# A change to a kernel

A Trainium2 kernel in Tile for eight cores. Each change is traced through the code before it is run; then its result is given, and at the end why.

## The inputs

From the reference program:

~~~python
D_MODEL = 1024
BATCH = 1
SEQ = 256
DEPTH = 2
GRID_W = 64
CTX_LEN = 256
N_MIXERS = 2
RET_HEADS = 4
RET_QK_DIM = D_MODEL // RET_HEADS
RET_V_DIM = 2 * D_MODEL // RET_HEADS
RET_CHUNK = 128
NAT_HEAD_DIM = 32
NAT_HEADS = D_MODEL // NAT_HEAD_DIM
NAT_WIN_ROWS = 8
NAT_WIN_COLS = 16
MLP_HIDDEN = 4 * D_MODEL
ROPE_BASE = 10000.0
LN_EPS = 1e-5
DN_ALPHA = (2.0 * DEPTH) ** 0.25
DN_BETA = (8.0 * DEPTH) ** -0.25
N_RET_LAYERS = (DEPTH + 1) // 2
N_NAT_LAYERS = DEPTH // 2
kernel_name = 'hybrid_retention_natten_dit'
_drawn_inputs = setup_float32
def setup_float32(seed: int = 0) -> dict:
    key = jax.random.key(0)
    ks = jax.random.split(key, 17)
    f32 = jnp.float32
    def nrm(k, shape, scale):
        return jax.random.normal(k, shape, f32) * scale
    qk_w = RET_HEADS * RET_QK_DIM
    v_w = RET_HEADS * RET_V_DIM
    base_decay = jnp.log(-jnp.log(1.0 - 2.0 ** (-5.0 - jnp.arange(RET_HEADS, dtype=f32))))
    return {
        'x': nrm(ks[0], (BATCH, SEQ, D_MODEL), 1.0),
        'c': nrm(ks[1], (BATCH, D_MODEL), 1.0),
        'ctx': nrm(ks[2], (BATCH, CTX_LEN, D_MODEL), 1.0),
        'c_ctx': nrm(ks[3], (D_MODEL,), 1.0),
        'ada_w': nrm(ks[4], (DEPTH, D_MODEL, 6 * D_MODEL), 0.5 * D_MODEL ** -0.5),
        'ada_b': nrm(ks[5], (DEPTH, 6 * D_MODEL), 0.02),
        'ret_w_in': nrm(ks[6], (N_RET_LAYERS, D_MODEL, 2 * qk_w + 2 * v_w), D_MODEL ** -0.5),
        'ret_w_o': nrm(ks[7], (N_RET_LAYERS, v_w, D_MODEL), DN_BETA * v_w ** -0.5),
        'ret_decay': base_decay + nrm(ks[8], (N_RET_LAYERS, 2, RET_HEADS), 0.1),
        'nat_w_in': nrm(ks[9], (N_NAT_LAYERS, D_MODEL, 3 * D_MODEL), D_MODEL ** -0.5),
        'nat_w_o': nrm(ks[10], (N_NAT_LAYERS, D_MODEL, D_MODEL), DN_BETA * D_MODEL ** -0.5),
        'nat_rpb': nrm(ks[11], (N_NAT_LAYERS, NAT_HEADS, 2 * NAT_WIN_ROWS - 1, 2 * NAT_WIN_COLS - 1), 0.1),
        'mlp_w1': nrm(ks[12], (DEPTH, D_MODEL, MLP_HIDDEN), D_MODEL ** -0.5),
        'mlp_w2': nrm(ks[13], (DEPTH, MLP_HIDDEN, D_MODEL), DN_BETA * MLP_HIDDEN ** -0.5),
        'ln_g': 1.0 + nrm(ks[14], (DEPTH, 2, D_MODEL), 0.02),
        'ln_b': nrm(ks[15], (DEPTH, 2, D_MODEL), 0.02),
    }
def setup_float32(seed=0):
    import zlib
    import numpy as np
    out = dict(_drawn_inputs(seed))
    spreads = {}
    factors = {'ada_b': 3.274, 'nat_rpb': 64.0}
    for name, (base, spread) in spreads.items():
        noise = np.random.default_rng([zlib.crc32(name.encode()), seed]).standard_normal(out[name].shape)
        drawn = base * np.exp(spread * noise) if base else spread * noise
        out[name] = jnp.asarray(drawn.astype(out[name].dtype))
    for name, factor in factors.items():
        out[name] = (out[name] * factor).astype(out[name].dtype)
    return out
def setup_inputs():
    return {k: jnp.asarray(v).astype(jnp.bfloat16) for k, v in setup_float32(0).items()}
~~~

## The kernel

This version passes the check below. Parts that the changes do not touch are left out, as marked.

~~~python
import numpy as np
import ml_dtypes
from concourse import mybir, bass
from concourse.libnrt import PhysicalAddress
BF = mybir.dt.bfloat16
F32 = mybir.dt.float32
ALU = mybir.AluOpType
ACT = mybir.ActivationFunctionType
AX = mybir.AxisListType
GROUPS = [list(range(8))]
ALPHA = (2.0 * 2) ** 0.25
EPS = 1e-5
# ... lines 13 to 42 left out
def _f32_consts():
# ... lines 44 to 46 left out
    hm = (p[:, None] // 32 == np.arange(4)[None, :]) * (32 ** -0.5)
    return np.concatenate([diff, hm, same * (0.25 / 256.0), ALPHA * np.eye(128)], 1).astype(np.float32)
# ... lines 49 to 55 left out
def kernel(tc, ins, outs):
    import contextlib
    nc = tc.nc
    pid = nc.sync.partition_id()
    pid_a = nc.scalar.partition_id()
    jj = pid % 2
    hh = pid // 2
# ... lines 63 to 67 left out
    with contextlib.ExitStack() as es:
        cst = es.enter_context(tc.sbuf_pool(name="cst", bufs=1))
# ... lines 70 to 76 left out
            return psp.tile(shape, dt, name=nm, tag="bank")
        def after(dma, dep):
            tc.add_manual_dep(dma.ins, dep.ins.name, mybir.DependencyInfo(mybir.DependencyClass.Sync, mybir.DependencyReason.DATA), reason="pace")
            return dma
        V, S_, P_, T_ = nc.vector, nc.scalar, nc.gpsimd, nc.tensor
        wz = cst.tile([128, 512], BF, name="wz")
        V.memset(wz[:], 0.0)
        wbank = wps.tile([128, 512], F32, name="wbank")
# ... lines 85 to 98 stand in the diff
        ab0a = cst.tile([128, 2], BF, name="ab0a")
        S_.dma_start(out=ab0a[:], in_=ins["ada_b"][0][bass.ds(pid_a * 256, 256)].rearrange("(b p) -> p b", p=128))
        cid = cst.tile([128, 128], BF, name="cid")
        S_.dma_start(out=cid[:], in_=bfc[:, 0:128])
        ident = cid[:]
        cb = cst.tile([128, 992], BF, name="cb")
        flip = cb[:, 544:672]
        neg = cb[:, 672:736].unsqueeze(1).broadcast_to([128, 4, 64])
        xown = act.tile([128, 2, 1024], BF, name="xown", tag="t4c")
        nc.sync.dma_start(out=xown[:, 0], in_=ins["x"][0][bass.ds(jj * 128, 128), :])
        nc.sync.dma_start(out=xown[:, 1], in_=ins["ctx"][0][bass.ds(jj * 128, 128), :])
        win = ins["ret_w_in"][0].rearrange("(k p) n -> p k n", p=128)
        wqk = wts.tile([128, 8, 2, 256], BF, name="wqk", tag="wqk")
        def load_wk(i):
            return nc.sync.dma_start(out=wqk[:, 4 * i:4 * i + 4, 1], in_=win[:, 4 * i:4 * i + 4, bass.ds(hh * 256 + 1024, 256)])
        load_wk(0)
        th = cst.tile([128, 2, 8], F32, name="th")
        S_.activation(th[:], cvec[:], ACT.Exp, scale=-1.0)
        V.tensor_scalar(out=th[:], in0=th[:], scalar1=1.0, scalar2=None, op0=ALU.add)
        V.reciprocal(th[:], th[:])
        scv = cst.tile([128, 8, 2], BF, name="scv")
        V.tensor_tensor(out=scv[:].rearrange("p k v -> p v k"), in0=th[:], in1=cvec[:], op=ALU.mult)
        fc = cst.tile([128, 388], F32, name="fc")
        diff, hm, blk, aid = fc[:, 0:128], fc[:, 128:132], fc[:, 132:260], fc[:, 260:388]
        dec = cst.tile([128, 2], BF, name="dec")
        S_.dma_start(out=dec[:], in_=ins["ret_decay"][0].rearrange("a b -> b a").broadcast_to([128, 2]))
        def ada_mm(w, nb):
            ps = bank([128, nb, 2], nm="ps_ada")
            for b in range(nb):
                for k in range(8):
                    T_.matmul(ps[:, b], lhsT=w[:, k, 128 * b:128 * b + 128], rhs=scv[:, k], start=(k == 0), stop=(k == 7))
            return ps
        def ada_send(ps, ab, nb, nm, st):
            mine = cst.tile([128, 2, nb], F32, name=f"mm{nm}")
            ev = V.tensor_tensor(out=mine[:], in0=ps[:].rearrange("p b v -> p v b"), in1=ab.unsqueeze(1).broadcast_to([128, 2, nb]), op=ALU.add)
            full = cst.tile([128, 2, 8, nb], F32, name=f"mf{nm}")
# ... lines 135 to 139 left out
        warm(11)
        ps = ada_mm(aw0a, 2)
# ... lines 142 to 147 left out
        told = cc.remote_sem_update_broadcast(passed).ins
        ij = cst.tile([64, 12, 2, 4, 16], BF, name="ij")
        for j in range(2):
            P_.tensor_copy(ij[:, :, j], ident[0:64, 0:48].rearrange("p (g c) -> p g c", c=4).unsqueeze(3).broadcast_to([64, 12, 4, 16]))
        after(load_wk(1), ev0)
        nc.sync.dma_start(out=wqk[:, :, 0], in_=win[:, :, bass.ds(hh * 256, 256)])
        wv = wts.tile([128, 8, 512], BF, name="wv", tag="wv")
        nc.sync.dma_start(out=wv[:], in_=win[:, :, bass.ds(hh * 512 + 2048, 512)])
        rope = cst.tile([128, 257], F32, name="rope")
        nc.sync.dma_start(out=rope[:], in_=ropec[bass.ds(jj * 128, 128), :])
        nc.sync.dma_start(out=fc[:, 0:132], in_=f32c[:, 0:132])
        wg = wts.tile([128, 8, 512], BF, name="wg", tag="wg")
        nc.sync.dma_start(out=wg[:], in_=win[:, :, bass.ds(hh * 512 + 4096, 512)])
        cosT = rope[:, 0:128].rearrange("p (r f) -> p r f", r=2).unsqueeze(2).broadcast_to([128, 2, 2, 64])
        sinT = rope[:, 128:256].rearrange("p (r f) -> p r f", r=2).unsqueeze(2).broadcast_to([128, 2, 2, 64])
        J = rope[:, 256:257]
        aw0b = wts.tile([128, 8, 512], BF, name="aw0b", tag="aw1")
        ab0b = cst.tile([128, 4], BF, name="ab0b")
        xT = act.tile([128, 2, 8, 128], BF, name="xT", tag="t4a")
        hT0 = act.tile([128, 2, 8, 128], BF, name="hT0", tag="t4b")
        for s in range(2):
            pt = bank([128, 8, 128], BF, nm="ps_xT")
            for k in range(8):
                T_.transpose(pt[:, k], xown[:, s, 128 * k:128 * k + 128], ident)
# ... lines 172 to 177 left out
        S_.dma_start(out=ab0b[:], in_=ins["ada_b"][0][bass.ds(pid_a * 512 + 2048, 512)].rearrange("(b p) -> p b", p=128))
        warm(4)
        op1 = cst.tile([128, 2, 8], F32, name="op1")
        V.tensor_scalar(out=op1[:], in0=mod0[:, :, 8:16], scalar1=1.0, scalar2=None, op0=ALU.add)
# ... lines 182 to 238 left out
        def rope_lat(ps, i):
            pv = ps[:].rearrange("p (r x f) -> p r x f", r=2, x=2)
# ... lines 241 to 243 left out
            first = V.tensor_tensor(out=ra, in0=pv, in1=cosT, op=ALU.mult)
            V.tensor_tensor(out=rb, in0=pv, in1=sinT, op=ALU.mult)
            V.tensor_tensor(out=ov[:, :, 0], in0=ra[:, :, 0], in1=rb[:, :, 1], op=ALU.subtract)
            V.tensor_tensor(out=ov[:, :, 1], in0=ra[:, :, 1], in1=rb[:, :, 0], op=ALU.add)
            return first
        def qk_tr(i, s):
            pt = bank([128, 2, 128], BF, nm="ps_qkT")
            for d in range(2):
                T_.transpose(pt[:, d], qkb[:, s, i, 128 * d:128 * d + 128], ident)
            V.tensor_copy((kT if i else qT)[:, :, s], pt[:])
        psk = proj(0, wqk[:, :, 1], 256)
        ps = proj(1, wqk[:, :, 1], 256)
        S_.activation(qkb[:, 1, 1], ps[:], ACT.Copy)
        psq = proj(0, wqk[:, :, 0], 256)
        ps = proj(1, wqk[:, :, 0], 256)
        S_.copy(qkb[:, 1, 0], ps[:])
        rope_lat(psk, 1)
        rope_lat(psq, 0)
        ps = proj(0, wv[:])
        S_.copy(vv[:, 0], ps[:])
# ... lines 264 to 266 left out
        ps = proj(1, wv[:])
        evkv = V.tensor_copy(vv[:, 1], ps[:])
        for arm in tc.SwitchCoreId([mybir.EngineType.Pool], n=128):
            pa = PhysicalAddress.from_phys(arm.pa.phys ^ 1)
            cc.remote_dma(kvp[:], kv[:], remote_sem=arrived, pid=pa.pnc, routing_id=arm.pa.rid, dma_engine_mask=0xFFFF)
# ... lines 272 to 278 left out
        def silu_gate(ps):
            tg = tmp.tile([128, 512], F32, name="tg")
            S_.activation(tg[:], ps[:], ACT.Exp, scale=-1.0)
            S_.activation(tg[:], tg[:], ACT.Ln, bias=1.0)
            S_.activation(tg[:], tg[:], ACT.Exp, scale=-1.0)
            return tg, ps
        def silu_mul(s, t):
            V.tensor_tensor(out=sg[:, s], in0=t[0][:], in1=t[1][:], op=ALU.mult)
# ... lines 287 to 289 left out
        after(nc.sync.dma_start(out=cb[:, 128:992], in_=bfc[:, 128:992]), evkv)
        nc.sync.dma_start(out=fc[:, 132:388], in_=f32c[:, 132:388])
        xr = act.tile([128, 2, 256], BF, name="xr")
        for s in range(2):
            for j in range(2):
                v = ins[("x", "ctx")[s]][0][bass.ds(pid * 16 + 128 * j, 16), :]
                nc.sync.dma_start(out=xr[64 * j:64 * j + 64, s], in_=v.rearrange("t (c f) -> c t f", c=4))
        wo = wts.tile([128, 4, 1024], BF, name="wo", tag="wo")
        after(nc.sync.dma_start(out=wo[:], in_=ins["ret_w_o"][0].rearrange("(e p) n -> p e n", p=128)), ev0b)
        lng = cst.tile([128, 4, 256], BF, name="lng")
        lnb = cst.tile([128, 4, 256], BF, name="lnb")
        for n in range(4):
            for t_, nm in ((lng, "ln_g"), (lnb, "ln_b")):
                v = ins[nm].rearrange("a b (c f) -> c (a b) f", c=4)
                P_.dma_start(out=t_[0:64, n], in_=v[:, n].unsqueeze(1).broadcast_to([4, 16, 256]))
        for t_ in (lng, lnb):
            P_.dma_start(out=t_[64:128], in_=t_[0:64])
        w1, w2 = [], []
        def load_w1(l, dep=None):
            w = wts.tile([128, 8, 512], BF, name=f"w1_{l}", tag=("w10", "wqk")[l])
            d = nc.sync.dma_start(out=w[:], in_=ins["mlp_w1"][l].rearrange("(k p) n -> p k n", p=128))
            if dep is not None:
                after(d, dep)
            w1.append(w)
        def load_w2(l, dep=None):
            w = wts.tile([128, 4, 1024], BF, name=f"w2_{l}", tag=("w20", "wv")[l])
            d = nc.sync.dma_start(out=w[:], in_=ins["mlp_w2"][l].rearrange("(e p) n -> p e n", p=128))
            if dep is not None:
# ... lines 318 to 327 stand in the diff
            nc.sync.dma_start(out=pad[16 * r:16 * r + 16, 48:79], in_=ins["nat_rpb"][0][:, 7 - r:11 - r, :])
        nc.sync.dma_start(out=pad_dram[:, :], in_=pad[:])
        def mod_rows(l, parts, gates):
            mb = cst.tile([128, 64], BF, name=f"modbf{l}")
            for o, a in parts:
                V.tensor_copy(mb[:, o:o + 16].rearrange("p (n u c) -> p n c u", n=2, u=2), a.rearrange("p (n c u) -> p n c u", n=2, u=2))
            o, a = gates
            V.tensor_copy(mb[:, o:64].rearrange("p (v n i) -> p v n i", n=2, i=8), a)
            return mb
        def mod_rows2(l, mb):
            pt = bank([64, 128], BF, nm="ps_modT")
            T_.transpose(pt[:], mb[:], ident)
            rows = cst.tile([64, 128], BF, name=f"modrows{l}")
            V.tensor_copy(rows[:], pt[:])
            return rows
        def row_pair(rows, x):
            ps = bank([128, 2, 2, 128], nm="ps_rows")
            for n in range(2):
# ... lines 346 to 359 stand in the diff
        def sel_c(c):
            o = 368 + 48 - 16 * c
            return cb[:, o:o + 128]
        class Block:
            def __init__(self, st, *dsts):
                self.ctx = tc.collective(replica_groups=GROUPS, shared_outs=[d[:] for d in dsts], sems=len(dsts), stream=st)
                self.cc = self.ctx.__enter__()
                self.dsts, self.n = dsts, 0
            def send(self, src, out=None, **kw):
                dst, sem = self.dsts[self.n], self.cc.sems[self.n]
                self.n += 1
                i = self.cc.remote_dma_broadcast_einops(dst[:] if out is None else out(dst), src, remote_sem=sem, **kw)
                self.cc.wait_inc(sem, i, acquire=[dst[:]])
                if self.n == len(self.dsts):
                    self.ctx.__exit__(None, None, None)
                return dst
            def a2a(self, src):
                return self.send(src, rearrange="R (S t) f -> S (R t) f", sizes={"S": 8, "t": 16})
            def gather(self, src):
                return self.send(src, out=lambda d: d[:].rearrange("p r j c t -> p r (j c t)"), repeat="R p f -> S p R f")
        def rc_tile(nm, tag):
            return act.tile([128, 1024], BF, name=f"rc{nm}", tag=tag)
        def hT_tile(nm, tag):
            return [act.tile([128, 8, 2, 4, 16], BF, name=f"hT{nm}{u}", tag=f"{tag}{u}") for u in "ab"]
        def rstd_chain(out, var):
            S_.activation(out, var, ACT.Ln, bias=epsc[:])
            S_.activation(out, out, ACT.Exp, scale=-0.5)
        S = act.tile([128, 2, 3, 128], BF, name="S")
        def scores(o, kt):
            ps = bank([128, 3, 128], nm="ps_s")
            for d in range(2):
                T_.matmul(ps[:, 0], lhsT=kt[:, d, 0], rhs=qT[:, d, 0], start=(d == 0), stop=(d == 1))
            for d in range(2):
                T_.matmul(ps[:, 1:3].rearrange("p a b -> p (a b)"), lhsT=kt[:, d, 1], rhs=qT[:, d].rearrange("p a b -> p (a b)"), start=(d == 0), stop=(d == 1))
            V.scalar_tensor_tensor(out=S[:, o, 0:2], in0=ps[:, 0:2], scalar=1.0 / 16.0, in1=msk[:, o], op0=ALU.mult, op1=ALU.mult)
            V.scalar_tensor_tensor(out=S[:, o, 2], in0=ps[:, 2], scalar=1.0 / 16.0, in1=msk[:, o, 0], op0=ALU.mult, op1=ALU.mult)
# ... lines 396 to 398 left out
        xb = Block(1, rc_tile("c0", "rcB0"), *hT_tile("c0", "hTc0"), rc_tile("c1", "rcB1"), *hT_tile("c1", "hTc1"))
        mb0 = mod_rows(0, [(0, mod0b[:, 0, 8:24]), (16, mod0b[:, 1, 8:24])], (32, m0v[:, :, 0::3]))
        class LN:
# ... lines 402 to 405 left out
            def begin(self):
                self.ps = bank([128, 256], nm="ps_red")
                if self.bf:
                    T_.matmul(self.ps[:], lhsT=cb[:, 736:864], rhs=self.ax, start=True, stop=False)
                    T_.matmul(self.ps[:], lhsT=cb[:, 864:992], rhs=self.ax, start=False, stop=False)
                else:
                    T_.matmul(self.ps[:], lhsT=aid, rhs=self.ax, start=True, stop=False)
            def add(self, rc, sel, last):
                for c in range(4):
                    T_.matmul(self.ps[:], lhsT=sel(c), rhs=rc[:, 256 * c:256 * c + 256], start=False, stop=(last and c == 3))
            def s1(self):
                self.mv = [act.tile([128, 1], F32, name=f"mv{self.nm}{i}") for i in range(2)]
                V.tensor_reduce(out=self.mv[0][:], in_=self.ps[:], axis=AX.X, op=ALU.add)
                sq = tmp.tile([128, 256], BF, name="sqs")
                S_.activation(sq[:], self.ps[:], ACT.Square, accum_out=self.mv[1][:])
            def s2(self):
                self.pm = bank([128, 2], nm="ps_st")
                for i in range(2):
                    T_.matmul(self.pm[:, i:i + 1], lhsT=blk, rhs=self.mv[i][:], start=True, stop=True)
            def s3(self):
                tot = act.tile([128, 4], F32, name=f"tot{self.nm}")
                V.tensor_scalar(out=tot[:, 2:3], in0=self.pm[:, 0:1], scalar1=self.pm[:, 0:1], scalar2=self.pm[:, 1:2], op0=ALU.mult, op1=ALU.subtract)
                V.tensor_scalar(out=tot[:, 2:3], in0=tot[:, 2:3], scalar1=-1.0, scalar2=0.0, op0=ALU.mult, op1=ALU.max)
                rstd_chain(tot[:, 3:4], tot[:, 2:3])
                self.tot = tot
            def n1(self, A):
                self.t_ = tmp.tile([128, 256], F32, name="lnt")
# ... lines 433 to 445 left out
            def tr(self):
                self.pt = [bank([128, 128], BF, nm="ps_hT") for u in range(2)]
                for u in range(2):
                    T_.transpose(self.pt[u][:], self.hb[:, 128 * u:128 * u + 128], ident)
            def send(self, block):
                hT = []
                for u in range(2):
                    hs = act.tile([128, 128], BF, name=f"hs{self.nm}{u}")
                    self.ev = V.tensor_copy(hs[:], self.pt[u][:])
                    hT.append(block.gather(hs[:]))
                return hT
        onT, rst, on, omv = [], [], [], []
        def o_stats(s):
# ... lines 459 to 462 left out
            omv.append(mv)
            r_ = act.tile([128, 1], F32, name=f"orstd{s}")
            rstd_chain(r_[:], mv[:, 1:2])
            rst.append(r_)
        def on_mul(s):
            o_ = act.tile([128, 512], BF, name=f"on{s}", tag=f"PT{2 + s}")
            V.scalar_tensor_tensor(out=o_[:], in0=po[s][:], scalar=omv[s][:, 0:1], in1=sg[:, s], op0=ALU.subtract, op1=ALU.mult)
            on.append(o_)
        def on_tr(s):
            pt = bank([128, 4, 128], BF, nm="ps_onT")
            for e4 in range(4):
                T_.transpose(pt[:, e4], on[s][:, 128 * e4:128 * e4 + 128], ident)
            o_ = act.tile([128, 4, 128], BF, name=f"onT{s}", tag=f"PT{s}")
            S_.copy(o_[:], pt[:])
            onT.append(o_)
        def ab(nm, pair, li):
            a_ = cst.tile([128, 256], F32, name=f"A{nm}")
            b_ = cst.tile([128, 256], F32, name=f"B{nm}")
            V.scalar_tensor_tensor(out=a_[:], in0=pair[:, 1], scalar=1.0, in1=lng[:, li], op0=ALU.add, op1=ALU.mult)
            V.scalar_tensor_tensor(out=b_[:], in0=pair[:, 1], scalar=1.0, in1=lnb[:, li], op0=ALU.add, op1=ALU.mult)
            V.tensor_tensor(out=b_[:], in0=b_[:], in1=pair[:, 0], op=ALU.add)
            return a_, b_
        po = []
        def o_mm(s):
# ... lines 487 to 491 left out
            for n, (o, b, v_) in enumerate(seq):
                T_.matmul(ps[:], lhsT=S[:, o, b], rhs=v_, start=(n == 0), stop=(n == len(seq) - 1))
            po.append(ps)
        silu_mul(0, g0)
        gt1, rws = [], []
# ... lines 497 to 499 left out
        psg = proj(1, wg[:], 512, {4: head0, 6: lambda: rws.append(mod_rows2(0, mb0))})
        rows0 = rws[0]
# ... lines 502 to 504 left out
        gt1.append(gate_row(rows0, 32, "g1_0"))
# ... lines 506 to 508 left out
        ys = [act.tile([128, 1024], BF, name=f"ys{s}", tag=f"uT{s}") for s in range(2)]
        def y_mm(s, n, mid=None):
            ps = bank([128, 512], nm="ps_y")
            for e4 in range(4):
                if mid is not None and e4 == 2:
                    mid()
                T_.matmul(ps[:], lhsT=onT[s][:, e4], rhs=wo[:, e4, 512 * n:512 * n + 512], start=(e4 == 0), stop=(e4 == 3))
            return ps
        def y_ev(s, n, ps):
            return V.scalar_tensor_tensor(out=ys[s][:, 512 * n:512 * n + 512], in0=ps[:], scalar=rst[s][:], in1=gt1[s][:, 512 * n:512 * n + 512], op0=ALU.mult, op1=ALU.mult)
        y_ev(0, 0, y_mm(0, 0))
        evy0 = y_ev(0, 1, y_mm(0, 1))
        rcs.append(xb.a2a(ys[0][:]))
# ... lines 522 to 553 stand in the diff
        def fblk(kk):
            return 2 * (kk % 4) + kk // 4
        def mlp1(l, hT, uT, m, mid=None):
            ps = bank([128, 2, 8, 16], nm="ps_u")
            for kk in range(8):
                if mid is not None and kk == 4:
                    mid()
                T_.matmul(ps[:], lhsT=w1[l][:, fblk(kk), 128 * m:128 * m + 128], rhs=rhs_k(hT, kk), start=(kk == 0), stop=(kk == 7))
            return square_relu(ps, uT, m)
        def square_relu(ps, uT, m):
# ... lines 564 to 566 left out
            return V.tensor_tensor(out=uT[:, m].rearrange("p j r t -> p (j r t)"), in0=ru[:], in1=ru[:], op=ALU.mult)
        def mlp1_halves(l, hT, uT, mids):
            ps = [bank([128, 2, 8, 16], nm="ps_u") for m in range(4)]
            for u in range(2):
                for m in range(4):
                    if (u, m) in mids:
                        mids[u, m]()
                    for kk in range(4 * u, 4 * u + 4):
                        T_.matmul(ps[m][:], lhsT=w1[l][:, fblk(kk), 128 * m:128 * m + 128], rhs=rhs_k(hT, kk), start=(kk == 0), stop=(kk == 7))
                    if u == 1:
                        square_relu(ps[m], uT, m)
        def mlp2_mm(l, uT, j, mid=None):
            ps = [bank([128, 512], nm="ps_y2") for n in range(2)]
            for n, ms in ((0, (0, 1, 2)), (1, (0, 1, 2)), (0, (3,)), (1, (3,))) if j == 0 else ((0, (0, 1, 2, 3)), (1, (0, 1, 2, 3))):
                if mid is not None and ms == (3,) and n == 0:
                    mid()
                for m in ms:
                    T_.matmul(ps[n][:], lhsT=uT[:, m, j].rearrange("p r t -> p (r t)"), rhs=w2[l][:, m, 512 * n:512 * n + 512], start=(m == 0), stop=(m == 3))
            return ps
        def mlp2_ev(ps, ys, j, gt):
            for n in range(2):
                ev = V.tensor_tensor(out=ys[:, j, 512 * n:512 * n + 512], in0=ps[n][:], in1=gt[:, 512 * n:512 * n + 512], op=ALU.mult)
            return ev
        def mlp2(l, uT, ys, j, gt):
            return mlp2_ev(mlp2_mm(l, uT, j), ys, j, gt)
        def new_u(nm):
            return act.tile([128, 4, 2, 8, 16], BF, name=f"uT{nm}", tag=f"uT{int(nm) % 2}")
        def new_ys(nm, tag):
            return act.tile([128, 2, 1024], BF, name=f"ysm{nm}", tag=tag)
        uT = [new_u("0"), new_u("1")]
        ysm = [new_ys("m00", "t4b"), new_ys("m01", "t4a")]
        def lc1a():
            lc[1].add(rcs[1], sel_c, True)
            lc[1].s1()
        def lc1():
            lc[1].s2()
# ... lines 603 to 609 stand in the diff
        def load_nw(i, dep=None):
            d = nc.sync.dma_start(out=nw[:, i], in_=nwin[:, :, bass.ds(pid * 128 + 1024 * i, 128)])
            if dep is not None:
                after(d, dep)
        rcm = [[None] * 2, [None] * 2]
        ps0 = mlp2_mm(0, uT[0], 0)
        mlp2_ev(ps0, ysm[0], 0, gt2[0])
        pada = ada_mm(aw1, 6)
        lc[1].tr()
        hT1[1] = lc[1].send(xb)
        mf1 = cst.tile([128, 2, 8, 6], F32, name="mf1")
        xb = Block(0, rc_tile("m00", "rcA0"), mf1, rc_tile("m01", "rcA1"))
        rcm[0][0] = xb.a2a(ysm[0][:, 0])
        mm1 = cst.tile([128, 2, 6], F32, name="mm1")
        V.tensor_tensor(out=mm1[:], in0=pada[:].rearrange("p b v -> p v b"), in1=ab1[:].unsqueeze(1).broadcast_to([128, 2, 6]), op=ALU.add)
        xb.send(mm1[:], repeat="R p v b -> S p v R b")
        ax1[1] = lc[1].resid(0)
        mod1 = mf1[:].rearrange("p v r b -> p v (r b)")
        ev01 = mlp2(0, uT[0], ysm[0], 1, gt2[0])
        rcm[0][1] = xb.a2a(ysm[0][:, 1])
        biasr = act.tile([128, 2, 4, 4, 64], BF, name="biasr", tag="t4e")
        for r in range(4):
            src = bass.AP(pad_dram, r * 16 * 128, [[1, 64], [128, 16], [1, 64]])
            d = nc.sync.dma_start(out=biasr[64 * (r % 2): 64 * (r % 2) + 64, r // 2].rearrange("p h i k -> p (h i) k"), in_=src)
            if r == 0:
                after(d, ev01)
        le = [LN("e0", ax1[0], 0), LN("e1", ax1[1], 1)]
        hT2 = [None] * 2
        mb1 = mod_rows(1, [(0, mod1[:, 0, 0:16]), (16, mod1[:, 1, 0:16]), (32, mod1[:, 0, 24:40])],
                         (48, mod1[:, 0:1].rearrange("p v (n i) -> p v n i", n=6)[:, :, 2::3]))
        evu = mlp1(0, hT1[1], uT[1], 0)
# ... lines 641 to 643 left out
        nc.sync.dma_start(out=nwo[:], in_=ins["nat_w_o"][0])
        mlp1(0, hT1[1], uT[1], 1)
        m2 = []
        mlp1(0, hT1[1], uT[1], 2, lambda: m2.append(mod_rows2(1, mb1)))
        rows1 = m2[0]
        AB1 = [ab("10", row_pair(rows1, 0), 1)]
        le[0].begin()
        for j in range(2):
            le[0].add(rcm[0][j], lambda c, j=j: sel_e(c, j), j == 1)
        le[0].s1()
        def le0():
            le[0].s2()
# ... lines 656 to 662 stand in the diff
        hT2[0] = le[0].send(xb)
        mlp2_ev(pse, ysm[1], 0, gt2[1])
        rcm[1][0] = xb.a2a(ysm[1][:, 0])
        mlp2(0, uT[1], ysm[1], 1, gt2[1])
        rcm[1][1] = xb.a2a(ysm[1][:, 1])
        xe = Block(2, *hT_tile("e1", "hTe1"))
        g1n = gate_row(rows1, 48, "g1n", "g1_0")
        AB1.append(ab("11", row_pair(rows1, 2), 1))
        ax2 = le[0].resid(1)
        P_.tensor_tensor(out=nwo[:], in0=nwo[:], in1=g1n[:], op=ALU.mult)
        kN = act.tile([128, 2, 256], BF, name="kN")
        vN = act.tile([128, 4, 128], BF, name="vN")
        qz = act.tile([128, 4, 256], BF, name="qz", tag="qz")
        def nat_proj(i, s):
            ps = bank([128, 2, 8, 16], nm="ps_nat")
            for kk in range(8):
                T_.matmul(ps[:], lhsT=nw[:, i, fblk(kk)], rhs=rhs_k(hT2[s], kk), start=(kk == 0), stop=(kk == 7))
            return ps[:].rearrange("p j r t -> p (j r t)")
        def nat_v(s, ps=None):
            ps = nat_proj(2, s) if ps is None else ps
            vT = tmp.tile([128, 256], BF, name="vT")
            S_.copy(vT[:], ps)
            return vT
        def nat_vt(s, vT, eng):
            pt = bank([128, 2, 128], BF, nm="ps_vT")
            for j in range(2):
                T_.transpose(pt[:, j], vT[:, 128 * j:128 * j + 128], ident)
            eng.tensor_copy(vN[:, 2 * s:2 * s + 2], pt[:])
        nmx = act.tile([128, 2, 2, 4], F32, name="nmx")
        sme = act.tile([128, 2, 2, 4], F32, name="sme")
# ... lines 693 to 702 stand in the diff
                    T_.matmul(ps[:, i].rearrange("p (i k) -> p i k", i=4), lhsT=flip, rhs=neg, start=False, stop=True)
            SC[j, hp, s] = ps
        def smax(j, hp, s):
            V.tensor_reduce(out=nmx[:, j, s, 2 * hp:2 * hp + 2], in_=SC[j, hp, s][:], axis=AX.X, op=ALU.max, negate=True)
        def sexp(j, hp, s):
            Pm = act.tile([128, 2, 256], BF, name=f"Pm{j}{hp}{s}")
            for i in range(2):
                h = 2 * hp + i
                S_.activation(Pm[:, i], SC[j, hp, s][:, i], ACT.Exp, bias=nmx[:, j, s, h:h + 1], accum_out=sme[:, j, s, h:h + 1])
            Ps[j, hp, s] = Pm
        def ptr(j, hp, s, eng):
            pt = bank([128, 4, 128], BF, nm="ps_pT")
            for i in range(2):
                for k in range(2):
                    T_.transpose(pt[:, 2 * i + k], Ps[j, hp, s][:, i, 128 * k:128 * k + 128], ident)
            PT = act.tile([128, 4, 128], BF, name=f"PT{j}{hp}{s}", tag=f"PT{2 * j + hp}")
            if eng is not S_:
                eng.tensor_copy(PT[:], pt[:])
            else:
                S_.copy(PT[:], pt[:])
            PTs[j, hp, s] = PT
        def pv(j, hp, s):
            if s not in pso:
                pso[s] = bank([128, 2, 128], nm="ps_on")
            for i in range(2):
                h = 2 * hp + i
                for k in range(2):
                    T_.matmul(pso[s][:, j, 32 * h:32 * h + 32], lhsT=PTs[j, hp, s][:, 2 * i + k], rhs=vN[:, 2 * s + k, 32 * h:32 * h + 32], start=(k == 0), stop=(k == 1))
        ysn = new_ys("n", "t4c")
        rcn = [None] * 2
        ol = act.tile([128, 2, 128], F32, name="ol")
        def comb1():
            mn = act.tile([128, 2, 4], F32, name="mn")
            V.tensor_tensor(out=mn[:], in0=nmx[:, :, 0], in1=nmx[:, :, 1], op=ALU.min)
            V.tensor_tensor(out=cmb[:], in0=mn[:].unsqueeze(2).broadcast_to([128, 2, 2, 4]), in1=nmx[:], op=ALU.subtract)
# ... lines 738 to 756 stand in the diff
        def nat_o2(j, ob):
            pt = bank([128, 128], BF, nm="ps_obT")
            T_.transpose(pt[:], ob[:], ident)
            oT = act.tile([128, 128], BF, name=f"oT{j}")
            V.tensor_copy(oT[:], pt[:])
            return oT
        xn = []
        def nat_out(j, oT):
# ... lines 765 to 794 stand in the diff
        sexp(0, 0, 0)
        score(0, 1, 0)
        smax(0, 1, 0)
# ... lines 798 to 859 stand in the diff
        ln = LN("n", ax2, 0)
        ln.begin()
        warm(2)
        for j in range(2):
            ln.add(rcn[j], lambda c, j=j: sel_e(c, j), j == 1)
        ln.s1()
        warm(4)
        ln.s2()
        ln.s3()
        ln.n1(AB2[0][:])
        ln.n2(AB2[1][:])
        warm(6)
# ... lines 872 to 878 stand in the diff
        ys3 = new_ys("m1", "t4d")
        mlp1_halves(1, hT3, u3, {})
        fps, fpm = [], []
        fmv = [act.tile([128, 1], F32, name=f"fmv{i}") for i in range(2)]
        ftot, fhb = act.tile([128, 2], F32, name="ftot"), act.tile([128, 256], BF, name="fhb")
        def fin_add(j):
            for c in range(4):
                T_.matmul(fps[j][:], lhsT=sel_e(c, j), rhs=rc3[j][:, 256 * c:256 * c + 256], start=False, stop=(c == 3))
        def fin_stats(j):
            h = slice(64 * j, 64 * j + 64)
# ... lines 889 to 894 stand in the diff
        def fin_norm(j):
            h = slice(64 * j, 64 * j + 64)
            m, t_ = fpm[j], ftot
            V.tensor_scalar(out=t_[h, 0:1], in0=m[h, 0:1], scalar1=m[h, 0:1], scalar2=m[h, 1:2], op0=ALU.mult, op1=ALU.subtract)
            V.tensor_scalar(out=t_[h, 0:1], in0=t_[h, 0:1], scalar1=-1.0, scalar2=0.0, op0=ALU.mult, op1=ALU.max)
            S_.activation(t_[h, 1:2], t_[h, 0:1], ACT.Ln, bias=epsc[h])
            S_.activation(t_[h, 1:2], t_[h, 1:2], ACT.Exp, scale=-0.5)
            x = tmp.tile([128, 256], F32, name="lnt")
            V.scalar_tensor_tensor(out=x[h], in0=fps[j][h], scalar=m[h, 0:1], in1=lng[h, 3], op0=ALU.subtract, op1=ALU.mult)
            return x
        def fin_send(j, x):
            h, t_ = slice(64 * j, 64 * j + 64), ftot
            V.scalar_tensor_tensor(out=fhb[h], in0=x[h], scalar=t_[h, 1:2], in1=lnb[h, 3], op0=ALU.mult, op1=ALU.add)
            xf.send(fhb[h], repeat="R p f -> S p R f")
        rc3 = []
        for j in range(2):
            mlp2(1, u3, ys3, j, g2n)
            rc3.append(xf.a2a(ys3[:, j]))
        for j in range(2):
            fps.append(bank([128, 256], nm="ps_f"))
            T_.matmul(fps[j][:], lhsT=aid, rhs=ax3, start=True, stop=False)
        ov = outs[0][0].rearrange("(j r t) (c f) -> c j t r f", j=2, r=8, c=4)
# ... lines 917 to 924 stand in the diff
            for c in range(4):
                engs[c].dma_start(out=ov[c, j], in_=og[64 * j + 16 * c:64 * j + 16 * c + 16])
~~~

## The check

Each version is built for the chip and then run in the instruction-level simulator with its race detector on. The run must end, and the outputs must be finite and agree with the reference within bounds. A version can fail by a data race, a semaphore race, a deadlock, NaN or inf, wrong values, a read of memory that it has not written, or a refusal by the build. The simulator fills memory that was never written with NaN and refuses most reads of bytes that still belong to an earlier tile. Tile gives a tile its slot at its first write; tiles of one tag take their slots in the order in which the code first writes them, while other ready work may be reordered; a deadlock over slots is found when the kernel is built.

## Change 1, to the kernel above

~~~diff
--- before.py
+++ after.py
@@ -85,14 +85,14 @@
         def warm(n, cols=512):
             for _ in range(n):
                 T_.matmul(wbank[:, 0:cols], lhsT=wz[:, 0:128], rhs=wz[:, 0:cols], start=True, stop=True)
-        S_.preload_act_table_set("natural_log_exp_and_others")
         epsc = cst.tile([128, 1], F32, name="epsc")
         V.memset(epsc[:], EPS)
         pad = cst.tile([64, 128], BF, name="pad")
         V.memset(pad[:], 0.0)
         cvec = cst.tile([128, 2, 8], BF, name="cvec")
-        nc.sync.dma_start(out=cvec[:, 0], in_=ins["c"][0].rearrange("(p k) -> p k", p=128))
+        S_.dma_start(out=cvec[:, 0], in_=ins["c"][0].rearrange("(p k) -> p k", p=128))
         S_.dma_start(out=cvec[:, 1], in_=ins["c_ctx"][:].rearrange("(p k) -> p k", p=128))
+        S_.preload_act_table_set("natural_log_exp_and_others")
         adw = [ins["ada_w"][l].rearrange("(p k) n -> p k n", p=128) for l in range(2)]
         aw0a = wts.tile([128, 8, 256], BF, name="aw0a", tag="aw1")
         nc.sync.dma_start(out=aw0a[:], in_=adw[0][:, :, bass.ds(pid * 256, 256)])
@@ -318,10 +318,8 @@
                 after(d, dep)
             w2.append(w)
         aw1 = wts.tile([128, 8, 768], BF, name="aw1", tag="aw1b")
-        def load_aw1(i, dep=None):
-            d = nc.sync.dma_start(out=aw1[:, 4 * i:4 * i + 4], in_=adw[1][:, 4 * i:4 * i + 4, bass.ds(pid * 768, 768)])
-            if dep is not None:
-                after(d, dep)
+        def load_aw1(a, b):
+            nc.sync.dma_start(out=aw1[:, a:b], in_=adw[1][:, a:b, bass.ds(pid * 768, 768)])
         ab1 = cst.tile([128, 6], BF, name="ab1")
         nc.sync.dma_start(out=ab1[:], in_=ins["ada_b"][1][bass.ds(pid * 768, 768)].rearrange("(b p) -> p b", p=128))
         for r in range(4):
@@ -346,14 +344,21 @@
                 for u in range(2):
                     T_.matmul(ps[:, n, u], lhsT=ij[:, 2 * (x + n) + u].rearrange("p j c t -> p (j c t)"), rhs=rows[:], start=True, stop=True)
             return ps[:].rearrange("p n u f -> p n (u f)")
-        def gate_row(rows, r, nm, tag=None):
-            t_ = cst.tile([128, 1024], BF, name=nm, tag=tag or nm)
+        def gate_mm(rows, r):
+            pss = []
             for n in range(2):
                 ps = bank([128, 4, 128], nm="ps_gate")
                 for i in range(4):
                     T_.matmul(ps[:, i], lhsT=ident[0:64, r + 4 * n + i:r + 4 * n + i + 1].broadcast_to([64, 128]), rhs=rows[:], start=True, stop=True)
-                S_.copy(t_[:, 512 * n:512 * n + 512], ps[:].rearrange("p i f -> p (i f)"))
+                pss.append(ps)
+            return pss
+        def gate_cp(pss, nm, tag=None):
+            t_ = cst.tile([128, 1024], BF, name=nm, tag=tag or nm)
+            for n in range(2):
+                S_.copy(t_[:, 512 * n:512 * n + 512], pss[n][:].rearrange("p i f -> p (i f)"))
             return t_
+        def gate_row(rows, r, nm, tag=None):
+            return gate_cp(gate_mm(rows, r), nm, tag)
         def sel_e(c, j):
             o = 128 + 112 - (64 * j + 16 * c)
             return cb[:, o:o + 128]
@@ -522,32 +527,34 @@
         silu_mul(1, g1)
         on_mul(1)
         load_w1(0, evy0)
-        load_aw1(0)
-        AB0 = [ab("00", row_pair(rows0, 0), 0)]
+        load_aw1(0, 3)
         lc = [LN(f"c{s}", xr[:, s], s, bf=True) for s in range(2)]
         hT1, ax1 = [None] * 2, [None] * 2
+        rp0 = row_pair(rows0, 0)
         lc[0].begin()
         warm(2)
         lc[0].add(rcs[0], sel_c, True)
         lc[0].s1()
+        AB0 = [ab("00", rp0, 0)]
         on_tr(1)
+        gmm = gate_mm(rows0, 48)
         lc[0].s2()
         lc[0].s3()
+        gt1.append(gate_cp(gmm, "g1_1"))
         lc[0].n1(AB0[0][0][:])
         lc[0].n2(AB0[0][1][:])
         psy0 = y_mm(1, 0)
         lc[0].tr()
         hT1[0] = lc[0].send(xb)
-        gt1.append(gate_row(rows0, 48, "g1_1"))
         psy1 = y_mm(1, 1)
         y_ev(1, 0, psy0)
         evy1 = y_ev(1, 1, psy1)
         rcs.append(xb.a2a(ys[1][:]))
         load_w2(0, evy1)
-        load_aw1(1)
+        load_aw1(3, 8)
         ax1[0] = lc[0].resid(0)
         AB0.append(ab("01", row_pair(rows0, 2), 0))
-        gt2 = [gate_row(rows0, 40, "g2_0"), gate_row(rows0, 56, "g2_1")]
+        gt2 = [gate_row(rows0, 40, "g2_0")]
         lc[1].begin()
         def rhs_k(hT, kk):
             return hT[kk // 4][:, :, :, kk % 4, :].rearrange("p r j t -> p j r t")
@@ -603,7 +610,8 @@
             lc[1].s3()
             lc[1].n1(AB0[1][0][:])
             lc[1].n2(AB0[1][1][:])
-        mlp1_halves(0, hT1[0], uT[0], {(1, 1): lc1a, (1, 3): lc1})
+        mlp1_halves(0, hT1[0], uT[0], {(1, 0): lambda: gt2.append(gate_row(rows0, 56, "g2_1")), (1, 2): lc1a})
+        lc1()
         nwin = ins["nat_w_in"][0].rearrange("(k p) n -> p k n", p=128)
         nw = wts.tile([128, 3, 8, 128], BF, name="nw", tag="wg")
         nwo = wts.tile([128, 1024], BF, name="nwo", tag="wo")
@@ -656,7 +664,8 @@
             le[0].s3()
             le[0].n1(AB1[0][0][:])
             le[0].n2(AB1[0][1][:])
-        mlp1(0, hT1[1], uT[1], 3, le0)
+        mlp1(0, hT1[1], uT[1], 3)
+        le0()
         xb = Block(1, *hT_tile("e0", "hTe0"), rc_tile("m10", "rcB0"), rc_tile("m11", "rcB1"))
         pse = mlp2_mm(0, uT[1], 0)
         le[0].tr()
@@ -693,10 +702,12 @@
         cmb = act.tile([128, 2, 2, 4], F32, name="cmb")
         SC, Ps, PTs = {}, {}, {}
         pso = {}
-        def score(j, hp, s):
+        def score(j, hp, s, mid=None):
             ps = bank([128, 2, 256], nm="ps_sn")
             for i in range(2):
                 h = 2 * hp + i
+                if mid is not None and i == 1:
+                    mid()
                 T_.matmul(ps[:, i], lhsT=qz[:, h, 128 * j:128 * j + 128], rhs=kN[:, s], start=True, stop=(s == 1))
                 if s == 0:
                     T_.matmul(ps[:, i], lhsT=flip, rhs=biasr[:, j, h].rearrange("p i k -> p (i k)"), start=False, stop=False)
@@ -738,19 +749,19 @@
             S_.activation(cmb[:], cmb[:], ACT.Exp)
         def heads(t):
             return t.rearrange("p (h d) -> p h d", h=4)
-        def comb2(j):
-            den = act.tile([128, 2, 4], F32, name=f"den{j}")
-            V.tensor_tensor(out=den[:], in0=cmb[:, j], in1=sme[:, j], op=ALU.mult)
-            rs = act.tile([128, 4], F32, name=f"rs{j}")
-            V.tensor_tensor(out=rs[:], in0=den[:, 0], in1=den[:, 1], op=ALU.add)
+        def comb2():
+            den = act.tile([128, 2, 2, 4], F32, name="den")
+            V.tensor_tensor(out=den[:], in0=cmb[:], in1=sme[:], op=ALU.mult)
+            rs = act.tile([128, 2, 4], F32, name="rs")
+            V.tensor_tensor(out=rs[:], in0=den[:, :, 0], in1=den[:, :, 1], op=ALU.add)
             V.reciprocal(rs[:], rs[:])
-            cw = act.tile([128, 2, 4], F32, name=f"cw{j}")
-            V.tensor_tensor(out=cw[:], in0=cmb[:, j], in1=rs[:].unsqueeze(1).broadcast_to([128, 2, 4]), op=ALU.mult)
-            V.tensor_tensor(out=heads(ol[:, j]), in0=heads(pso[0][:, j]), in1=cw[:, 0].unsqueeze(2).broadcast_to([128, 4, 32]), op=ALU.mult)
+            cw = act.tile([128, 2, 2, 4], F32, name="cw")
+            V.tensor_tensor(out=cw[:], in0=cmb[:], in1=rs[:].unsqueeze(2).broadcast_to([128, 2, 2, 4]), op=ALU.mult)
+            V.tensor_tensor(out=ol[:].rearrange("p j (h d) -> p j h d", h=4), in0=pso[0][:].rearrange("p j (h d) -> p j h d", h=4), in1=cw[:, :, 0].unsqueeze(3).broadcast_to([128, 2, 4, 32]), op=ALU.mult)
             return cw
         def nat_o1(j, cw):
             oc = act.tile([128, 128], F32, name=f"oc{j}")
-            V.tensor_tensor(out=heads(oc[:]), in0=heads(pso[1][:, j]), in1=cw[:, 1].unsqueeze(2).broadcast_to([128, 4, 32]), op=ALU.mult)
+            V.tensor_tensor(out=heads(oc[:]), in0=heads(pso[1][:, j]), in1=cw[:, j, 1].unsqueeze(2).broadcast_to([128, 4, 32]), op=ALU.mult)
             ob = act.tile([128, 128], BF, name=f"ob{j}")
             V.tensor_tensor(out=ob[:], in0=ol[:, j], in1=oc[:], op=ALU.add)
             return ob
@@ -765,30 +776,32 @@
             for n in range(2):
                 ps = bank([128, 512], nm="ps_yn")
                 T_.matmul(ps[:], lhsT=oT[:], rhs=nwo[:, 512 * n:512 * n + 512], start=True, stop=True)
-                if n == 0 and j == 1:
+                if n == 1:
                     V.tensor_copy(ysn[:, j, 0:512], ps[:])
                 else:
                     S_.copy(ysn[:, j, 512 * n:512 * n + 512], ps[:])
             rcn[j] = xn[0].a2a(ysn[:, j])
         pairs = [(0, 0), (0, 1), (1, 0), (1, 1)]
+        le[1].begin()
         ps = nat_proj(1, 0)
         S_.copy(kN[:, 0], ps)
-        le[1].begin()
         for j in range(2):
             le[1].add(rcm[1][j], lambda c, j=j: sel_e(c, j), j == 1)
         le[1].s1()
         ps = nat_proj(0, 0)
+        for h in range(2):
+            S_.activation(qz[:, h], ps, ACT.Copy, scale=hm[:, h:h + 1])
         le[1].s2()
         le[1].s3()
-        for h in range(2):
-            S_.activation(qz[:, h], ps, ACT.Copy, scale=hm[:, h:h + 1])
         le[1].n1(AB1[1][0][:])
         le[1].n2(AB1[1][1][:])
         vT = nat_v(0)
-        le[1].tr()
-        hT2[1] = le[1].send(xe)
-        score(0, 0, 0)
-        xn.append(Block(0, rc_tile("n0", "rcA0"), rc_tile("n1", "rcA1"), *hT_tile("n", "hTc1")))
+        def e1_send():
+            le[1].tr()
+            hT2.append(le[1].send(xe))
+            xn.append(Block(0, rc_tile("n0", "rcA0"), rc_tile("n1", "rcA1"), *hT_tile("n", "hTc1")))
+        score(0, 0, 0, e1_send)
+        hT2[1] = hT2.pop()
         for h in range(2, 4):
             S_.activation(qz[:, h], ps, ACT.Copy, scale=hm[:, h:h + 1])
         smax(0, 0, 0)
@@ -798,62 +811,64 @@
         sexp(0, 1, 0)
         score(1, 0, 0)
         smax(1, 0, 0)
-        score(1, 1, 0)
         sexp(1, 0, 0)
-        smax(1, 1, 0)
-        nat_vt(0, vT, V)
         load_w1(1, le[1].ev)
         load_w2(1)
         psk, psv = [bank([128, 2, 8, 16], nm="ps_nat") for i in range(2)]
-        for u in range(2):
-            for i, ps in ((1, psk), (2, psv)):
-                for kk in range(4 * u, 4 * u + 4):
-                    T_.matmul(ps[:], lhsT=nw[:, i, fblk(kk)], rhs=rhs_k(hT2[1], kk), start=(kk == 0), stop=(kk == 7))
-                if i == 1 and u == 1:
-                    S_.copy(kN[:, 1], ps[:].rearrange("p j r t -> p (j r t)"))
-        sexp(1, 1, 0)
-        ptr(0, 0, 0, V)
+        def ctx_proj(i, ps, u):
+            for kk in range(4 * u, 4 * u + 4):
+                T_.matmul(ps[:], lhsT=nw[:, i, fblk(kk)], rhs=rhs_k(hT2[1], kk), start=(kk == 0), stop=(kk == 7))
+        ctx_proj(1, psk, 0)
+        ctx_proj(2, psv, 0)
+        ctx_proj(1, psk, 1)
+        S_.copy(kN[:, 1], psk[:].rearrange("p j r t -> p (j r t)"))
+        score(1, 1, 0)
+        smax(1, 1, 0)
+        ctx_proj(2, psv, 1)
         score(0, 0, 1)
         smax(0, 0, 1)
+        sexp(1, 1, 0)
+        nat_vt(0, vT, V)
+        ptr(0, 0, 0, V)
         vT = nat_v(1, psv[:].rearrange("p j r t -> p (j r t)"))
         sexp(0, 0, 1)
-        ptr(0, 1, 0, V)
         score(0, 1, 1)
         smax(0, 1, 1)
+        ptr(0, 1, 0, V)
         sexp(0, 1, 1)
         nat_vt(1, vT, V)
         pv(0, 0, 0)
-        ptr(1, 0, 0, V)
         score(1, 0, 1)
         smax(1, 0, 1)
+        ptr(1, 0, 0, V)
         sexp(1, 0, 1)
-        ptr(0, 0, 1, V)
+        pv(0, 1, 0)
         score(1, 1, 1)
         smax(1, 1, 1)
+        sexp(1, 1, 1)
+        ptr(0, 0, 1, V)
+        warm(1)
         comb1()
-        sexp(1, 1, 1)
-        pv(0, 1, 0)
         ptr(1, 1, 0, V)
+        pv(1, 0, 0)
         ptr(0, 1, 1, V)
+        pv(0, 0, 1)
         warm(2)
-        pv(0, 0, 1)
-        pv(1, 0, 0)
+        pv(1, 1, 0)
+        ptr(1, 0, 1, V)
         pv(0, 1, 1)
-        warm(1)
-        pv(1, 1, 0)
-        cw0 = comb2(0)
-        ob0 = nat_o1(0, cw0)
-        ptr(1, 0, 1, V)
-        oT0 = nat_o2(0, ob0)
+        warm(2)
         ptr(1, 1, 1, S_)
         pv(1, 0, 1)
-        cw1 = comb2(1)
+        warm(1)
+        cw = comb2()
+        pv(1, 1, 1)
+        warm(1)
+        ob0 = nat_o1(0, cw)
+        ob1 = nat_o1(1, cw)
+        oT0 = nat_o2(0, ob0)
+        oT1 = nat_o2(1, ob1)
         nat_out(0, oT0)
-        pv(1, 1, 1)
-        ob1 = nat_o1(1, cw1)
-        warm(1)
-        oT1 = nat_o2(1, ob1)
-        warm(1)
         nat_out(1, oT1)
         AB2 = ab("2", row_pair(rows1, 4), 2)
         g2n = gate_row(rows1, 56, "g2n", "g1_1")
@@ -872,7 +887,7 @@
         ln.tr()
         hT3 = ln.send(xn[0])
         ax3 = ln.resid(2)
-        warm(8)
+        warm(6)
         og = act.tile([128, 8, 256], BF, name="og", tag="t4e")
         xf = Block(1, rc_tile("f0", "rcB0"), rc_tile("f1", "rcB1"), og[0:64], og[64:128])
         u3 = new_u("2")
@@ -889,6 +904,8 @@
             V.tensor_reduce(out=fmv[0][h], in_=fps[j][h], axis=AX.X, op=ALU.add)
             sq = tmp.tile([128, 256], BF, name="sqs")
             S_.activation(sq[h], fps[j][h], ACT.Square, accum_out=fmv[1][h])
+        def fin_mean(j):
+            h = slice(64 * j, 64 * j + 64)
             fpm.append(bank([128, 2], nm="ps_fst"))
             for i in range(2):
                 T_.matmul(fpm[j][:, i:i + 1], lhsT=blk[h], rhs=fmv[i][h], start=True, stop=True)
@@ -917,8 +934,10 @@
         fin_add(0)
         fin_stats(0)
         fin_add(1)
+        fin_mean(0)
         x0 = fin_norm(0)
         fin_stats(1)
+        fin_mean(1)
         fin_send(0, x0)
         fin_send(1, fin_norm(1))
         for j, engs in enumerate(((nc.sync,) * 4, (nc.scalar, nc.gpsimd, nc.sync, nc.scalar))):
~~~

### Trace

1. The hunks, in order.
   - Hunk 1: the `cvec[:, 0]` load moves from `nc.sync` to `S_`, and the table preload follows the two `cvec` loads.
   - Hunk 2: `load_aw1(a, b)` takes a row range of `aw1` [128, 8, 768].
   - Hunk 3: `gate_row` splits into `gate_mm` (two "bank" tiles) and `gate_cp`.
   - Hunk 4: `rp0` comes before `lc[0].begin()`, `ab("00", ...)` after `s1`; `g1_1` is made earlier; `gt2` starts with one entry.
   - Hunk 5: `mlp1_halves` gets mids at (1,0) and (1,2), and `lc1()` follows it.
   - Hunk 6: `le0()` follows `mlp1(..., 3)`.
   - Hunk 7: `score` takes a `mid` before its second head.
   - Hunk 8: `comb2` handles both j; `den`, `rs`, `cw`, `ol` change shape; `nat_o1` indexes `cw[:, j, 1]`.
   - Hunk 9: the engine choice in `nat_out` changes for `ysn` (tag t4c); `le[1].begin()`, the `qz` writes, `e1_send` and `hT2` are reordered.
   - Hunk 10: scores, `ctx_proj`, `ptr`, `pv`, `comb2` and `nat_o1` are reordered.
   - Hunk 11: `warm(8)` becomes `warm(6)`.
   - Hunks 12 and 13: `fin_mean` is split from `fin_stats`.

2. Hunks 1 and 2. `cvec` halves are both written by DMAs before `S_.activation(th[:], cvec[:], ...)`. The preload names the same set. `load_aw1(0, 3)` and `load_aw1(3, 8)` cover rows 0..7 once, and `ada_mm(aw1, 6)` comes after both. These close.

3. Hunks 3 and 4: does any name get read before it exists? `rp0` is read by `ab("00", rp0, 0)` before `n1(AB0[0][0][:])`. `gt1` has `g1_0` at index 0 and receives `g1_1` before `y_ev(1, 0, psy0)` reads `gt1[1]`. The two `gmm` banks are copied out by `gate_cp` before `psy0`. Printed bank tiles live around `gate_cp` are `ps_red`, `pm` and the two gate banks, and the two gate banks have their last reader written ahead of the later `tr` pair and `psy1`. No circular wait.

4. Hunk 5: banks at mid (1,0). After u=0, four `ps_u` banks are live, plus `lc[1].ps`, making 5. `gate_row` wants 2 more, 7 in all; `wbank` is an eighth. PSUM has 8 banks. The pool's size is left out, so could a smaller one deadlock? With one slot free, gate bank n=0 is filled, and its `S_.copy` depends on nothing later, so its slot returns for n=1. No cycle shows. `gt2[1]` is appended here, long before `mlp2_ev(pse, ysm[1], 0, gt2[1])`. `lc1a` runs `add` and `s1` at (1,2), and `lc1()` runs `s2` to `n2` afterwards, before `lc[1].tr()`. Order kept.

5. Hunk 6. `le[0].s1()` precedes `le0()`, and `le[0].tr()` follows it. Closed.

6. Hunks 7 and 9: `score(0, 0, 0, e1_send)`. At i=0 the group in `ps[:, 0]` starts, adds the bias and stops with `flip`/`neg`. At i=1 `mid()` writes two transposes into other banks, then i=1 opens with `start=True` in the score's bank. The Trainium skill's page on PSUM says `first_mm` clears bits over the bank, not data; the first group is finished, so its values remain. `hT2.append(...)` makes three entries; `hT2[1] = hT2.pop()` takes the last first and leaves two. `qz[:, 0:2]` is written before this score, and heads 2 and 3 before `score(0, 1, 0)`. The `xe` block has two outputs and two sends, so it closes before the next `Block(0, ...)` opens. Closed.

7. Hunk 10: PT tags. The four s=1 transposes reuse PT0..PT3. `pv(0, 0, 0)` precedes `ptr(0, 0, 1)`; `pv(0, 1, 0)` precedes `ptr(0, 1, 1)`; `pv(1, 0, 0)` precedes `ptr(1, 0, 1)`; `pv(1, 1, 0)` precedes `ptr(1, 1, 1)`. `nat_vt(0, vT, V)` reads the old `vT` before `nat_v(1, ...)` writes the next. `psk` and `psv` sit in different banks, kk runs 0..3 then 4..7 with one start and one stop each, and `kN[:, 1]` is copied before `score(0, 0, 1)`. `comb1` follows `smax(1, 1, 1)`. No slot cycle.

8. Hunk 8: shapes of `comb2`. `cmb` and `sme` are [128, j, s, h]; `den[:, :, 0]` plus `den[:, :, 1]` sums over s into [128, 2, 4]; `rs.unsqueeze(2)` spreads over s. `ol` takes `pso[0]` as [128, 2, 4, 32] times `cw[:, :, 0].unsqueeze(3)`: three free dims, one PSUM input. All four s=0 `pv` calls precede it, and `pv(1, 1, 1)` writes `pso[1]`, another bank, ahead of `nat_o1`. The values agree with the per-j form.

9. Hunk 9: `nat_out`. Which columns does each trip write? For j=0, n=0, the `else` line runs: `S_.copy(ysn[:, j, 512 * n:512 * n + 512], ps[:])` writes columns 0..511. For j=0, n=1, the changed test `if n == 1:` is true, and the unchanged line below it runs: `V.tensor_copy(ysn[:, j, 0:512], ps[:])`. The destination is still 0:512, a constant that suited the old condition `n == 0 and j == 1`. So the product with `nwo[:, 512:1024]` lands over the first half. For j=1 the same happens.

10. Does anything else write `ysn[:, j, 512:1024]`? The tile is new (`new_ys("n", "t4c")`); the printed lines write it only in `nat_out`. Columns 512..1023 of both j, 1024 bytes per partition each, have no writer. The next line, `rcn[j] = xn[0].a2a(ysn[:, j])`, sends all 1024 columns, so it reads them on every schedule.

11. What lies in those bytes? Tag t4c was earlier `xown`, [128, 2, 1024] BF, 4096 bytes per partition, the same size as `ysn`. `xown` was fully loaded by two DMAs. `ysn` takes its slot at its first write, and the unwritten halves still belong to the earlier tile. The simulator refuses such a read; had the bytes never been written, they would be NaN. The overwrite of 0:512 itself is write after write on one tile, which Tile orders, so it is no race.

12. Remaining places. `fin_mean(0)` appends `fpm[0]` before `fin_norm(0)`, and `fin_mean(1)` appends `fpm[1]` before `fin_norm(1)`. `fmv` halves use separate partitions h. `warm(6)` touches only `wbank`. Closed.

13. Weighing. No deadlock or refusal follows from the printed lines, and the reorderings hold. The one certain fault is in `nat_out`: half of each `ysn` row is sent without having been written. It is met at `a2a(ysn[:, 0])`, before any wrong value can reach an output. The forecast is a refused read of another tile's stale bytes, with wrong values as the less likely form should that read get through.

Verdict before the run: it reads memory that it has not written, or goes out of bounds (chance of passing: 3 in 100).

### Result

The version read memory that it had not written, or went out of bounds.

~~~text
concourse.bass_interp.WorkerFailure: Worker process crashed during simulation: 2 (exit code 1), 3 (exit code 1), 5 (exit code 1)
Worker 2 raised RuntimeError: Attempt to read data for sbuf tensor ysmn_1193 (id: 147) accessed memory that's potentially conflicting with
- xown_136 (line 107, id: 14)
(The other workers' errors are in this exception's `raised`, and on stderr.)
~~~

## Trying a fix

Steps 9 to 11 found this fault. The message's `ysmn_1193` is the `ysn` tile and `xown_136` the earlier t4c tile whose bytes fill columns 512..1023. The repair must make the vector copy's destination follow n; the send must stay whole, so that line is the place.

~~~diff
--- before.py
+++ after.py
@@ -778,5 +778,5 @@
                 T_.matmul(ps[:], lhsT=oT[:], rhs=nwo[:, 512 * n:512 * n + 512], start=True, stop=True)
                 if n == 1:
-                    V.tensor_copy(ysn[:, j, 0:512], ps[:])
+                    V.tensor_copy(ysn[:, j, 512 * n:512 * n + 512], ps[:])
                 else:
                     S_.copy(ysn[:, j, 512 * n:512 * n + 512], ps[:])
~~~

With the patch, n=0 writes columns 0..511 by the scalar copy and n=1 writes 512..1023 by the vector copy, so each send reads 1024 written columns. Shapes, engines and slots stay as they were. The remaining risk is a second fault hidden behind the crash: a semaphore order in the reordered attention part, or in the final blocks, which the first run never reached. Chance of passing: 88 in 100.

The patched version passed the check.

The passing run confirms that the index slice cures the fault: with n = 1 the VectorE copy now fills columns 512 to 1023, and no slot or semaphore fault shows behind it. The patch gives up nothing of change 1; both engine choices and all the reorderings stay. It adds no order. No hunk was tested alone, and the patched version was not run on a chip.

## Why change 1 failed

The check refuses most reads of bytes that still belong to an earlier tile; the rule is the check's own, and the message bears it out. Before the change the constant 0:512 was right, because the branch ran only at n = 0 and the `else` line took its columns from n. A chip would be harmed as well: by the code, the second projection half overwrites the first, and stale bytes go to the other cores as the second half (not run).

The trace in hindsight. Step 9 decided it by running n = 0 and n = 1 by hand; steps 10 and 11 carried it to the refused read. Step 1 says that `ol` changes shape, which is false but does not touch the verdict: the tile stays [128, 2, 128], and only the view through which `comb2` writes it changes. Step 4 rested on the pool size, which is left out; the patched version, with the same order, shows that the build finds no slot cycle there. Its run also bears out steps 6, 7 and 8 for the simulator.

To carry over. When a change alters a branch's condition, substitute the new loop indices into every constant slice in the branch body, and check that the writes together cover the whole range that the next send reads.
